# A change to a kernel

A Trainium2 kernel in Tile. Each change is traced through the code before it is run; then its result is given, and at the end why.

## The inputs

From the reference program:

~~~python
D_MODEL = 1024
BATCH = 1
SEQ = 128
DEPTH = 1
DEC_BATCH = 1
DEC_SEQ = 1024
PAST_LEN = 256
GRID_W = 64
EPS = 1e-6
A_HEADS = 4
A_HEAD_DIM = 128
A_WIDTH = A_HEADS * A_HEAD_DIM
CHUNK = 128
MLA_HEADS = 4
QK_NOPE = 128
QK_ROPE = 64
V_HEAD = 128
B_WIDTH = MLA_HEADS * V_HEAD
Q_RANK = 256
KV_RANK = 128
AXIS_PAIRS = QK_ROPE // 4
ROPE_THETA = 10000.0
Q_BLOCK = 128
ATTN_SCALE = 1.0 / math.sqrt(QK_NOPE + QK_ROPE)
IN_WIDTHS = (A_WIDTH, A_WIDTH, A_WIDTH, Q_RANK, KV_RANK, QK_ROPE, B_WIDTH)
IN_WIDTH = 3 * A_WIDTH + Q_RANK + KV_RANK + QK_ROPE + B_WIDTH
MIX_WIDTH = A_WIDTH + B_WIDTH
kernel_name = 'hymba_chunkmlp_mla_diffusion_step'
_drawn_inputs = setup_inputs
def setup_inputs(seed: int = 0) -> dict:
    key = jax.random.key(seed)
    ks = jax.random.split(key, 20)
    def nrm(k, shape, scale=1.0):
        return jax.random.normal(k, shape, jnp.float32) * scale
    return {
        'x_prompt': nrm(ks[0], (BATCH, SEQ, D_MODEL)),
        'x_sample': nrm(ks[1], (DEC_BATCH, DEC_SEQ, D_MODEL)),
        'cache_ckv': nrm(ks[2], (DEC_BATCH, DEPTH, PAST_LEN, KV_RANK)),
        'cache_krope': nrm(ks[3], (DEC_BATCH, DEPTH, PAST_LEN, QK_ROPE)),
        'c': nrm(ks[4], (DEC_BATCH, D_MODEL)),
        'c_ctx': nrm(ks[5], (D_MODEL,)),
        'norm_g': 1.0 + nrm(ks[6], (DEPTH, D_MODEL), 0.02),
        'w_ada': nrm(ks[7], (DEPTH, D_MODEL, 3 * D_MODEL), D_MODEL ** -0.5),
        'b_ada': nrm(ks[8], (DEPTH, 3 * D_MODEL), 0.01),
        'w_in': nrm(ks[9], (DEPTH, D_MODEL, IN_WIDTH), D_MODEL ** -0.5),
        'w_s': nrm(ks[10], (DEPTH, A_HEADS, CHUNK, CHUNK), CHUNK ** -0.5),
        'b_s': nrm(ks[11], (DEPTH, A_HEADS, CHUNK), 0.02),
        'g_v': 1.0 + nrm(ks[12], (DEPTH, A_HEADS, A_HEAD_DIM), 0.02),
        'q_norm_g': 1.0 + nrm(ks[13], (DEPTH, Q_RANK), 0.02),
        'w_uq': nrm(ks[14], (DEPTH, Q_RANK, MLA_HEADS * (QK_NOPE + QK_ROPE)), Q_RANK ** -0.5),
        'kv_norm_g': 1.0 + nrm(ks[15], (DEPTH, KV_RANK), 0.02),
        'w_ukv': nrm(ks[16], (DEPTH, KV_RANK, MLA_HEADS * (QK_NOPE + V_HEAD)), KV_RANK ** -0.5),
        'w_o': nrm(ks[17], (DEPTH, MIX_WIDTH, D_MODEL), MIX_WIDTH ** -0.5),
        'final_g': 1.0 + nrm(ks[18], (D_MODEL,), 0.02),
    }
def setup_inputs(seed=0):
    import zlib
    import numpy as np
    out = dict(_drawn_inputs(seed))
    spreads = {}
    factors = {'cache_ckv': 7.759,
     'cache_krope': 8.0,
     'norm_g': 3.154,
     'b_ada': 5.478,
     'b_s': 65.832,
     'g_v': 73.047,
     'q_norm_g': 23.493,
     'kv_norm_g': 22.283,
     'final_g': 23.186}
    for name, (base, spread) in spreads.items():
        noise = np.random.default_rng([zlib.crc32(name.encode()), seed]).standard_normal(out[name].shape)
        drawn = base * np.exp(spread * noise) if base else spread * noise
        out[name] = __import__('jax').numpy.asarray(drawn.astype(out[name].dtype))
    for name, factor in factors.items():
        out[name] = (out[name] * factor).astype(out[name].dtype)
    return out
~~~

## The kernel

This version passes the check below. Parts that the changes do not touch are left out, as marked.

~~~python
import math
from contextlib import ExitStack
import concourse.bass as bass
import concourse.tile as tile
from concourse import mybir
from concourse.masks import make_identity
from concourse._compat import with_exitstack
F32 = mybir.dt.float32
F32R = mybir.dt.float32r
BF16 = mybir.dt.bfloat16
I32 = mybir.dt.int32
AF = mybir.ActivationFunctionType
ALU = mybir.AluOpType
AX = mybir.AxisListType
PSUM = bass.MemoryType.PSUM
P = 128
NT = 9
NS = 8
NK = 8
GW = 3 * P
EPS = 1e-6
ATTN_SCALE = 1.0 / math.sqrt(192.0)
CTX0 = 9 * P
def f32(ap):
    return ap.bitcast(F32)
@with_exitstack
def tile_hymba_step(ctx: ExitStack, tc: tile.TileContext, I, O):
    nc = tc.nc
    V, S, G, T = nc.vector, nc.scalar, nc.gpsimd, nc.tensor
    def opened(name, bufs=1, space=None, side=None):
        kw = dict(name=name, bufs=bufs, reuse_waits="tile")
        if space is not None:
            kw["space"] = space
        if side is not None:
# ... lines 35 to 39 left out
    def lo_of(lo, src, hi):
        V.tensor_tensor(lo, src, f32(hi), op=ALU.subtract)
    def pool_copy(out, in_):
        G.tensor_scalar(out, in_, 1.0, 0.0, op0=ALU.mult, op1=ALU.add)
    def rsqrt(pool, v, n, tag):
# ... lines 45 to 47 left out
        V.tensor_scalar(t.bitcast(I32), v.bitcast(I32), 1, None, op0=ALU.logical_shift_right)
        V.tensor_scalar(r.bitcast(I32), t.bitcast(I32), -1, 0x5F3759DF, op0=ALU.mult, op1=ALU.add)
        V.tensor_scalar(w, v, -0.5, None, op0=ALU.mult)
        for _ in range(3):
            if n == 1:
                V.scalar_tensor_tensor(t, r, r, w, op0=ALU.mult, op1=ALU.mult)
            else:
                V.tensor_tensor(t, r, r, op=ALU.mult)
                V.tensor_tensor(t, t, w, op=ALU.mult)
            V.scalar_tensor_tensor(r, t, 1.5, r, op0=ALU.add, op1=ALU.mult)
        return r
    def mean_eps(pool, ssq, n, width, tag):
        v = pool.tile([P, n], F32, tag=f"{tag}v", name=f"{tag}v")
        V.tensor_scalar(v, ssq, 1.0 / width, EPS, op0=ALU.mult, op1=ALU.add)
        return v
    def passes3(ps, terms):
        n = len(terms)
        for j, (wh, wl, xh, xl) in enumerate(terms):
# ... lines 66 to 71 stand in the diff
    c_sm, sm = opened("sm", bufs=2, side="right")
    c_pt, pst = opened("pst", bufs=2, space=PSUM)
    c_pa, psa = opened("psa", bufs=6, space=PSUM)
    ident = pc.tile([P, P], F32, tag="ident", name="ident")
    make_identity(nc, ident)
    ones = pc.tile([P, P], F32, tag="ones", name="ones")
    V.memset(ones, 1.0)
    cst = pc.tile([P, 64], F32, tag="cst", name="cst")
    nc.sync.dma_start(cst, I["cst"])
    condT = cst[:, 0:16].rearrange("p (c k) -> p c k", c=2)
    normg = cst[:, 16:24]
    badaT = cst[:, 24:48].rearrange("p (k j) -> p k j", j=3)
    gvT = cst[:, 48:52]
    qgT = cst[:, 52:54]
    cs = pc.tile([P, 2, 8], F32, tag="cs", name="cs")
    S.activation(cs, condT, AF.Silu)
    at = pc.tile([P, 8, 2, 2], F32, tag="at", name="at")
    gbias = pc.tile([P, 8], F32, tag="gbias", name="gbias")
    V.scalar_tensor_tensor(gbias, badaT[:, :, 1], 1.0, normg, op0=ALU.add, op1=ALU.mult)
    c_gd, gd = opened("gd", space=bass.MemoryType.DRAM)
    gdram = gd.tile([4, 512], F32, tag="gdram", name="gdram")
    scl = pc.tile([P, NT], F32, tag="scl", name="scl")
    nscl = pc.tile([P, NT], F32, tag="nscl", name="nscl")
    mixA = mx.tile([P, 4, NT * P], F32, tag="mixA", name="mixA")
# ... lines 96 to 99 left out
    def slot(i, name, shape, dt=F32):
        return (va if i < 8 else vb).tile([P] + shape, dt, tag=f"S{i}", name=name)
    hh, hl = {}, {}
    for k in range(NK):
        for g in range(3):
            hh[k, g] = ht.tile([P, GW], F32R, tag=f"hh{k}{g}", name=f"hh{k}{g}")
            hl[k, g] = ht.tile([P, GW], F32R, tag=f"hl{k}{g}", name=f"hl{k}{g}")
    wvr, xt = {}, {}
    wvh, wvl, wqh, wql = {}, {}, {}, {}
    def load_wv(k):
        wvr[k] = w1.tile([P, 512], F32, tag="wr", name=f"wvr{k}", bufs=2)
        nc.sync.dma_start(wvr[k], I["w_v"][k])
    def load_x(t, i):
        xt[t] = slot(i, f"x{t}", [1024])
        nc.sync.dma_start(xt[t], I["x"][t])
    def load_x_aside(t, c0):
        xt[t] = mixA[:, :, c0 : c0 + 256]
        nc.sync.dma_start(xt[t], I["x"][t].rearrange("p (h c) -> p h c", h=4))
# ... lines 118 to 123 left out
    def normalise(ts_, first=False):
        n = len(ts_)
        ssq = vb.tile([P, 3], F32, tag="ssq", name=f"ssq{ts_[0]}", bufs=2)
        for j, t in enumerate(ts_):
# ... lines 128 to 133 left out
        for j, t in enumerate(ts_):
            if first and j == 2:
                V.tensor_scalar(xt[t], xt[t], r[:, j : j + 1], None, op0=ALU.mult)
            elif first and j == 1:
                G.tensor_scalar(xt[t], xt[t], r[:, j : j + 1], 0.0, op0=ALU.mult, op1=ALU.add)
            else:
                S.activation(xt[t], xt[t], AF.Copy, scale=r[:, j : j + 1])
    def split_w1(k, raw, n, pre):
        h_ = w1.tile([P, n], F32R, tag=f"wh{k}", name=f"{pre}h{k}")
        l_ = w1.tile([P, n], F32R, tag=f"wl{k}", name=f"{pre}l{k}")
        pool_copy(h_, raw)
        G.tensor_tensor(l_, raw, f32(h_), op=ALU.subtract)
        return h_, l_
    NDVE = 6
    def matvec(acc, chunk, cond, k0=0, ndve=8, fold_rows=True):
        n = len(chunk)
        for i in range(n):
            kk = k0 + i
            sc = cs[:, cond, kk : kk + 1]
            if kk == 0:
                V.tensor_scalar(acc, chunk[i], sc, None, op0=ALU.mult)
            elif kk < ndve:
                V.scalar_tensor_tensor(acc, chunk[i], sc, acc, op0=ALU.mult, op1=ALU.add)
            else:
                S.activation(chunk[i], chunk[i], AF.Copy, scale=sc)
                if kk > ndve and fold_rows:
                    G.tensor_tensor(chunk[ndve - k0], chunk[ndve - k0], chunk[i], op=ALU.add)
    def load_ada(k, cond, slots):
        out = []
        for hf_ in range(2):
            ch = slot(slots[hf_], f"ada{k}{cond}{hf_}", [4, 256])
            nc.sync.dma_start(ch, I["ada_ss"][k][:, hf_ * 4 : hf_ * 4 + 4, :])
            out += [ch[:, i, :] for i in range(4)]
        return out
    def acc_tile(name):
        return va.tile([P, 256], F32, tag="acc", name=name, bufs=2)
    def mod_pe(parts, ps, rhs=None):
        n = len(parts)
        for c in range(2):
            for j, part in enumerate(parts):
                r = ones[:, 0:1] if rhs is None else rhs[j]
                T.matmul(ps[:, c : c + 1], part[:, c * P : (c + 1) * P], r, start=j == 0, stop=j == n - 1)
    def mod_act(k, cond, ps):
        S.activation(at[:, k, cond, 0:1], ps[:, 0:1], AF.Identity, bias=badaT[:, k, 0:1])
        S.activation(at[:, k, cond, 1:2], ps[:, 1:2], AF.Identity, bias=gbias[:, k : k + 1], scale=normg[:, k : k + 1])
    def transposes(k, ts_, ps):
        for j, t in enumerate(ts_):
            T.transpose(ps[:, j * P : (j + 1) * P], x_block(t, k), ident)
    def modulate(k, g, c0, c1, ps, cond):
        w = c1 - c0
        hf = va.tile([P, GW], F32, tag="hf", name=f"hf{k}{g}{c0}", bufs=3)
        S.activation(hh[k, g][:, c0:c1], ps, AF.Identity, bias=at[:, k, cond, 0:1], scale=at[:, k, cond, 1:2])
        S.activation(hf[:, :w], ps, AF.Identity, bias=at[:, k, cond, 0:1], scale=at[:, k, cond, 1:2])
        lo_of(hl[k, g][:, c0:c1], hf[:, :w], hh[k, g][:, c0:c1])
    def v_terms(k, t, acc):
        g, j = t // 3, t % 3
        sl = slice(j * P, (j + 1) * P)
        a, b = hh[k, g][:, sl], hl[k, g][:, sl]
        T.matmul(acc, a, wvh[k], start=k == 0, stop=False)
        T.matmul(acc, a, wvl[k], start=False, stop=False)
        T.matmul(acc, b, wvh[k], start=False, stop=k == NK - 1)
    ada = {}
    def stage_h(k, g):
        ts_ = [3 * g, 3 * g + 1, 3 * g + 2][: 3 if g < 2 else 2]
        w = len(ts_) * P
        ps = pst.tile([P, 512], F32, tag="t", name=f"xT{k}{g}")
# ... lines 200 to 202 left out
    def load_k(k):
        if k < NK:
            ada[k] = load_ada(k, 0, ADA[k % 3])
            load_wv(k)
# ... lines 207 to 210 left out
    def load_w2(i):
        w2raw[i] = slot(4 + i % 2, f"w2r{i}", [8, P])
        nc.sync.dma_start(w2raw[i], I["w_t"][i])
    def split_w2(i):
# ... lines 215 to 217 left out
        pool_copy(w2hi[i], w2raw[i])
        lo_of(w2lo[i], w2raw[i], w2hi[i])
# ... lines 220 to 222 left out
    def ctx_load(j):
# ... lines 224 to 226 left out
        nc.sync.dma_start(chalf[j], I["ada_ss"][j // 2][:, (j % 2) * 4 : (j % 2) * 4 + 4, :])
    def ctx_sum(k):
        acc = acc_tile(f"acc{k}1")
        for j in (2 * k, 2 * k + 1):
            rows = [chalf[j][:, i, :] for i in range(4)]
            matvec(acc, rows, 1, 4 * (j % 2), NDVE)
        def fin():
            ps = psa.tile([P, 512], F32, tag="acc", name=f"cps{k}")
            mod_pe([acc, rows[NDVE - 4]], ps[:, 0:2])
            mod_act(k, 1, ps[:, 0:2])
# ... lines 237 to 240 left out
    xps = {}
    def square(eng, t, out):
        junk = vb.tile([P, 1024], BF16, tag="junk", name=f"junk{t}")
        if eng is S:
# ... lines 245 to 247 left out
    def scale_x(eng, t, r):
        if eng is S:
            S.activation(xt[t], xt[t], AF.Copy, scale=r)
        elif eng is G:
            G.tensor_scalar(xt[t], xt[t], r, 0.0, op0=ALU.mult, op1=ALU.add)
        else:
            V.tensor_scalar(xt[t], xt[t], r, None, op0=ALU.mult)
    def first_stats(ts_, engs):
        ssq = vb.tile([P, 3], F32, tag="ssq", name=f"ssq{ts_[0]}", bufs=2)
        for j, t in enumerate(ts_):
            square(engs[j], t, ssq[:, j : j + 1])
        return rsqrt(vb, mean_eps(vb, ssq, 3, 1024.0, "x3"), 3, "x3")
    def h_pe(k, g):
        xps[k, g] = pst.tile([P, 512], F32, tag="t", name=f"xT{k}{g}")
        transposes(k, [3 * g, 3 * g + 1, 3 * g + 2], xps[k, g])
    def h_ev(k, g):
        modulate(k, g, 0, GW, xps[k, g][:, :GW], 0)
    def direct(k):
        mod_pe(ada[k], xps[k, 0][:, 384:386], [cs[:, 0, kk : kk + 1] for kk in range(8)])
    def v_block(k, ts_):
        for t in ts_:
            v_terms(k, t, vacc[t])
    engines = {mybir.EngineType.PE, mybir.EngineType.Activation, mybir.EngineType.DVE, mybir.EngineType.Pool}
    with tc.manual_schedule(engines=engines):
        warm = psa.tile([P, 512], F32, tag="acc", name="warm")
        for _ in range(22):
            T.matmul(warm[:, 0:P], ident, ones, start=True, stop=True)
        for t in (0, 1, 2):
            load_x(t, 6 + t)
        load_k(0)
        for t in (3, 4, 5):
            load_x(t, 6 + t)
        load_k(1)
        for t in range(6):
            vacc[t] = psa.tile([P, 512], F32, tag="acc", name=f"vacc{t}")
        r0 = first_stats([0, 1, 2], (S, V, S))
        for j, eng in enumerate((S, G, V)):
            scale_x(eng, j, r0[:, j : j + 1])
        wvh[0], wvl[0] = split_w1(0, wvr[0], 512, "v")
        xps[0, 0] = pst.tile([P, 512], F32, tag="t", name="xT00")
        direct(0)
        transposes(0, [0, 1, 2], xps[0, 0])
        mod_act(0, 0, xps[0, 0][:, 384:386])
        load_k(2)
        ssq1 = vb.tile([P, 3], F32, tag="ssq", name="ssq3", bufs=2)
        square(V, 3, ssq1[:, 0:1])
        square(V, 4, ssq1[:, 1:2])
        h_ev(0, 0)
        square(S, 5, ssq1[:, 2:3])
        r1 = rsqrt(vb, mean_eps(vb, ssq1, 3, 1024.0, "x3"), 3, "x3")
        v_block(0, (0, 1, 2))
        h_pe(1, 0)
        direct(1)
        for j, eng in enumerate((S, G, V)):
            scale_x(eng, 3 + j, r1[:, j : j + 1])
        wvh[1], wvl[1] = split_w1(1, wvr[1], 512, "v")
        h_pe(0, 1)
        mod_act(1, 0, xps[1, 0][:, 384:386])
        h_ev(0, 1)
        h_ev(1, 0)
        h_pe(1, 1)
        h_ev(1, 1)
        v_block(0, (3, 4, 5))
        sums = {}
        def rows_lo(k):
            sums[k] = acc_tile(f"acc{k}0")
            matvec(sums[k], ada[k][:4], 0)
        def rows_hi(k):
            matvec(sums[k], ada[k][4:], 0, 4)
            wvh[k], wvl[k] = split_w1(k, wvr[k], 512, "v")
        rows_lo(2)
        rows_hi(2)
        for k in range(2, NK):
            load_k(k + 1)
            h_pe(k, 0)
            v_block(k - 1, (0, 1, 2))
            mod_pe([sums[k]], xps[k, 0][:, 384:386])
            h_pe(k, 1)
            v_block(k - 1, (3, 4, 5))
            if k + 1 < NK:
                rows_lo(k + 1)
            mod_act(k, 0, xps[k, 0][:, 384:386])
            h_ev(k, 0)
            if k + 1 < NK:
                rows_hi(k + 1)
            h_ev(k, 1)
            if k == 6:
                load_x_aside(6, 6 * P)
                load_x_aside(7, 3 * P)
                nc.sync.dma_start(wsT, I["wsT"])
                nc.sync.dma_start(bsb, I["b_s"].broadcast_to([P, 512]))
                nc.sync.dma_start(kvg, I["kv_g"].broadcast_to([P, P]))
        v_block(NK - 1, range(6))
    normalise([6, 7])
    ctx_load(0)
    ctx_load(1)
    load_w2(0)
    load_w2(1)
    for j in range(2, 6):
        ctx_load(j)
    gv = {}
    def v_post(ts_):
        n = len(ts_)
        ssv = vb.tile([P, 3, 4], F32, tag="ssv", name=f"ssv{ts_[0]}", bufs=2)
        for j, t in enumerate(ts_):
            gv[t] = vb.tile([P, 4, P], F32, tag="gv", name=f"gv{t}", bufs=3)
            S.activation(gv[t], vacc[t].rearrange("p (h d) -> p h d", h=4), AF.Gelu_apprx_tanh)
            sq = vb.tile([P, 4, P], F32, tag="junk", name=f"sq{t}")
            G.tensor_tensor(sq, gv[t], gv[t], op=ALU.mult)
            V.tensor_reduce(ssv[:, j, :], sq, axis=AX.X, op=ALU.add)
# ... lines 358 to 360 left out
        for j, t in enumerate(ts_):
            rb = r[:, 4 * j : 4 * j + 4].unsqueeze(2).broadcast_to([P, 4, P])
            G.tensor_tensor(gv[t], gv[t], rb, op=ALU.mult)
    def chunk_mix(t):
        ps = pst.tile([P, 512], F32, tag="t", name=f"mixp{t}")
        for h in range(4):
            T.matmul(ps[:, h * P : (h + 1) * P], gv[t][:, h, :], wsT[:, h, :], start=True, stop=True)
        for h in range(4):
            V.scalar_tensor_tensor(
                mixA[:, h, t * P : (t + 1) * P], ps[:, h * P : (h + 1) * P], gvT[:, h : h + 1], bsb[:, h, :],
                op0=ALU.mult, op1=ALU.add,
# ... lines 372 to 374 left out
    for t in (6, 7):
        vacc[t] = psa.tile([P, 512], F32, tag="acc", name=f"vacc{t}")
    csum = {}
    for k in range(1, NK + 1):
        if k < NK:
# ... lines 380 to 399 left out
    for i in range(2):
        nc.sync.dma_start(xt[8][i], I["x"][8][:, i * 512 : (i + 1) * 512])
    def channels(i, g, between=None):
        blk, h = divmod(i, 4)
        ps = psa.tile([P, 512], F32, tag="acc", name=f"tp{i}{g}")
        passes3(ps[:, :GW], [(w2hi[i][:, k, :], w2lo[i][:, k, :], hh[k, g], hl[k, g]) for k in range(NK)])
        gc = slice(g * GW, (g + 1) * GW)
        if blk == 2:
            S.activation(mixB[:, h, gc], ps[:, :GW], AF.Silu)
        else:
            tmp = va.tile([P, GW], F32, tag="hf", name=f"tmp{i}{g}", bufs=3)
            S.activation(tmp, ps[:, :GW], AF.Gelu_apprx_tanh if blk == 0 else AF.Silu)
            if between is not None:
                between()
            G.tensor_tensor(mixA[:, h, gc], mixA[:, h, gc], tmp, op=ALU.mult)
    def ctx_h(k):
        ps = pst.tile([P, 512], F32, tag="t", name=f"xT8{k}")
        transposes(k, [8], ps)
        modulate(k, 2, 2 * P, 3 * P, ps[:, :P], 1)
    def normalise8():
# ... lines 420 to 423 left out
        V.tensor_tensor(ssq[:, 0:1], ssq[:, 0:1], ssq[:, 1:2], op=ALU.add)
        r = rsqrt(vb, mean_eps(vb, ssq[:, 0:1], 1, 1024.0, "x1"), 1, "x1")
        for i in range(2):
            S.activation(xt[8][i], xt[8][i], AF.Copy, scale=r)
    normalise8()
    for n, (i, g) in enumerate(((0, 0), (0, 1), (1, 0), (1, 1), (2, 0), (2, 1))):
        k = (3, 4, 5, None, 6, 7)[n]
        if k is not None:
# ... lines 432 to 451 left out
    vacc[8] = psa.tile([P, 512], F32, tag="acc", name="vacc8")
    for k in range(NK):
# ... lines 454 to 462 left out
    mixB = mb.tile([P, 4, NT * P], F32, tag="mixB", name="mixB")
    c_vg, vg = opened("vg", side="left")
    def gate_sums(j):
        out = [vg.tile([P, 256], F32, tag="accg", name=f"accg{j}{cond}", bufs=4) for cond in range(2)]
        for hf_ in range(2):
            ch = vg.tile([P, 4, 256], F32, tag="ada", name=f"adag{j}{hf_}", bufs=2)
            nc.sync.dma_start(ch, I["ada_g"][j][:, 4 * hf_ : 4 * hf_ + 4, :])
            for cond in range(2):
                matvec(out[cond], [ch[:, i, :] for i in range(4)], cond, 4 * hf_)
        gbrow[j] = vg.tile([1, 512], F32, tag="gbrow", name=f"gbrow{j}")
        nc.sync.dma_start(gbrow[j], I["b_gate"][j : j + 1, :])
        return out
    gbrow = {}
    def gate_row(j, accs_):
        ps = pst.tile([P, 512], F32, tag="t", name=f"gps{j}")
        for cond in range(2):
            T.matmul(ps[0:1, cond * 256 : cond * 256 + 256], ones[:, 0:1], accs_[cond], start=True, stop=True)
        row = vg.tile([1, 512], F32, tag="grow", name=f"grow{j}")
        V.tensor_tensor(row, ps[0:1, :], gbrow[j], op=ALU.add)
        nc.sync.dma_start(gdram[j : j + 1, :], row)
    held = None
    for i in range(3, 12):
# ... lines 485 to 487 left out
        for g in range(3):
# ... lines 489 to 491 left out
            if g == 0 and held is not None:
                gate_row(i - 5, held)
        held = gs
        if i >= 4:
            k = i - 4
            raw = w1.tile([P, 512], F32, tag="wr", name=f"wqr{k}", bufs=2)
            nc.sync.dma_start(raw[:, :448], I["w_q"][k])
            wqh[k], wql[k] = split_w1(k, raw[:, :448], 448, "q")
    closed(c_vg)
    closed(c_va)
    c_zp, zp = opened("zp", side="right")
    zt = {}
    cqh = zp.tile([P, 2, NT * P], F32R, tag="cqh", name="cqh")
    cql = zp.tile([P, 2, NT * P], F32R, tag="cql", name="cql")
    wfh = zp.tile([P, 2, 4, P], F32R, tag="wfh", name="wfh")
    wfl = zp.tile([P, 2, 4, P], F32R, tag="wfl", name="wfl")
    wrh = zp.tile([P, 2, 256], F32R, tag="wrh", name="wrh")
# ... lines 509 to 514 stand in the diff
        raw = w1.tile([P, 512], F32, tag="wr", name=f"fr{h}", bufs=2)
        nc.sync.dma_start(raw[:, :384], I["w_qk"][h])
        ps = pst.tile([P, 512], F32, tag="t", name=f"fold{h}")
        for q in range(2):
            T.matmul(ps[:, q * P : (q + 1) * P], raw[:, q * P : (q + 1) * P], raw[:, 256:384], start=True, stop=True)
        for q in range(2):
            src = ps[:, q * P : (q + 1) * P]
            S.activation(wfh[:, q, h, :], src, AF.Copy, scale=qgT[:, q : q + 1])
            V.scalar_tensor_tensor(wfl[:, q, h, :], src, qgT[:, q : q + 1], f32(wfh[:, q, h, :]), op0=ALU.mult, op1=ALU.subtract)
    for h in range(4):
        fold(h)
    rraw = w1.tile([P, 512], F32, tag="wr", name="rraw", bufs=2)
    nc.sync.dma_start(rraw, I["w_uqr"])
    for q in range(2):
        src = rraw[:, q * 256 : (q + 1) * 256]
        S.activation(wrh[:, q, :], src, AF.Copy, scale=qgT[:, q : q + 1])
        V.scalar_tensor_tensor(wrl[:, q, :], src, qgT[:, q : q + 1], f32(wrh[:, q, :]), op0=ALU.mult, op1=ALU.subtract)
    kvn = zp.tile([P, NT, P], F32, tag="kvn", name="kvn")
    krd = zp.tile([P, NT, 2, 64], F32, tag="krd", name="krd")
    def z_stats(t, ps):
        zt[t] = zp.tile([P, 448], F32, tag="z", name=f"z{t}", bufs=2)
# ... lines 536 to 540 left out
        S.copy(zs, ps[:, :448])
        v = sm.tile([P, 2], F32, tag="zv", name=f"zv{t}")
        V.tensor_scalar(v[:, 0:1], ssz[:, 0:1], 1.0 / 256.0, EPS, op0=ALU.mult, op1=ALU.add)
        V.tensor_scalar(v[:, 1:2], ssz[:, 1:2], 1.0 / 128.0, EPS, op0=ALU.mult, op1=ALU.add)
# ... lines 545 to 547 left out
        V.scalar_tensor_tensor(kvn[:, t, :], zs[:, 256:384], r[:, 1:2], kvg, op0=ALU.mult, op1=ALU.mult)
        kr = zs[:, 384:448]
        if t < NS:
            t1 = sm.tile([P, 64], F32, tag="kr1", name=f"kr1{t}")
            t2 = sm.tile([P, 64], F32, tag="kr2", name=f"kr2{t}")
            G.tensor_tensor(t1, kr, rope[:, 0, t, :], op=ALU.mult)
            G.tensor_tensor(t2[:, 0:32], kr[:, 32:64], rope[:, 1, t, 0:32], op=ALU.mult)
            G.tensor_tensor(t2[:, 32:64], kr[:, 0:32], rope[:, 1, t, 32:64], op=ALU.mult)
            G.tensor_tensor(krd[:, t, 0, :], t1, t2, op=ALU.add)
            G.tensor_tensor(krd[:, t, 1, :], t1, t2, op=ALU.add)
        else:
            G.tensor_copy(krd[:, t, 0, :], kr)
            G.tensor_copy(krd[:, t, 1, :], kr)
            nc.sync.dma_start(O["new_ckv"], kvn[:, t, :])
            nc.sync.dma_start(O["new_krope"], kr)
    def cq_transpose(t):
        ps = pst.tile([P, 512], F32, tag="t", name=f"cqT{t}")
        for q in range(2):
            T.transpose(ps[:, q * P : (q + 1) * P], zt[t][:, q * P : (q + 1) * P], ident)
        src = ps[:, 0:256].rearrange("p (q c) -> p q c", q=2)
        dh = cqh[:, :, t * P : (t + 1) * P]
        S.copy(dh, src)
        lo_of(cql[:, :, t * P : (t + 1) * P], src, dh)
    for t in range(NT):
        g, j = t // 3, t % 3
        sl = slice(j * P, (j + 1) * P)
        ps = psa.tile([P, 512], F32, tag="acc", name=f"zacc{t}")
        for k in range(NK):
            a, b = hh[k, g][:, sl], hl[k, g][:, sl]
            T.matmul(ps[:, :448], a, wqh[k], start=k == 0, stop=False)
            T.matmul(ps[:, :448], a, wql[k], start=False, stop=False)
            T.matmul(ps[:, :448], b, wqh[k], start=False, stop=k == NK - 1)
# ... lines 580 to 582 left out
    cq_transpose(NT - 1)
    closed(c_w1)
    closed(c_ht)
    c_kv, kv = opened("kv", side="left")
    c_q2, qp2 = opened("q2", side="left")
    c_q1, qp1 = opened("q1", side="left")
    c_q0, qp0 = opened("q0", side="left")
    qpool = {0: qp0, 1: qp1, 2: qp2}
    kch = kv.tile([P, 11 * P], F32R, tag="kch", name="kch")
    kcl = kv.tile([P, 11 * P], F32R, tag="kcl", name="kcl")
    krh = kv.tile([P, 11 * P], F32R, tag="krh", name="krh")
    krl = kv.tile([P, 11 * P], F32R, tag="krl", name="krl")
    vh = kv.tile([P, 11, P], F32R, tag="vh", name="vh")
    vl = kv.tile([P, 11, P], F32R, tag="vl", name="vl")
    qnh, qnl, qr = {}, {}, {}
    def q_alloc(g):
        q = qpool[g].tile([P, 4, 4, GW], F32R, tag="q", name=f"q{g}")
        qnh[g], qnl[g], qr[g] = q[:, 0], q[:, 1], q[:, 2:4]
    def q_nope(g, h):
# ... lines 602 to 631 stand in the diff
                c0 = (2 * s_ + pr) * P
                T.transpose(tp[:, c0 : c0 + P], src[:, 2 * pr : 2 * pr + 2, :].rearrange("p h r -> p (h r)"), ident)
        n = len(srcs)
# ... lines 635 to 679 stand in the diff
    closed(c_pa)
    c_at, ap_ = opened("at", side="right")
    c_po, pso = opened("pso", bufs=1, space=PSUM)
# ... lines 683 to 713 stand in the diff
        su = sm.tile([P, 2], F32, tag="su", name=f"su{t}{h}", bufs=3)
        rs = sm.tile([P, 1], F32, tag="rs", name=f"rs{t}{h}", bufs=3)
        e = ap_.tile([P, 1280], F32, tag="e", name=f"e{t}{h}", bufs=6)
        es[t, h] = e
        def start():
            V.tensor_reduce(m[:, 0:1], lat_, axis=AX.X, op=ALU.max)
        def shift():
            V.tensor_reduce(m[:, 1:2], con_, axis=AX.X, op=ALU.max)
            V.scalar_tensor_tensor(nb, m[:, 0:1], m[:, 1:2], nscl[:, t : t + 1], op0=ALU.max, op1=ALU.mult)
            later(0.6, exps)
            later(1.3, lambda: spare_lo(1))
        def exps():
            for i, (src, sl) in enumerate(((con_, slice(1024, 1280)), (lat_, slice(0, 1024)))):
                S.activation(e[:, sl], src, AF.Exp, bias=nb, scale=scl[:, t : t + 1], accum_out=su[:, i : i + 1])
            later(1.9, divide)
        def divide():
            V.tensor_tensor(rs, su[:, 0:1], su[:, 1:2], op=ALU.add)
            V.reciprocal(rs, rs)
            G.tensor_scalar(e, e, rs, 0.0, op0=ALU.mult, op1=ALU.add)
            made.add(("e", t, h))
# ... lines 734 to 736 left out
    def logits(ps, qs, sl):
        qh_, ql_, qr_ = qs
        T.matmul(ps, qh_, kch[:, sl], start=True, stop=False)
        T.matmul(ps, qh_, kcl[:, sl], start=False, stop=False)
        T.matmul(ps, ql_, kch[:, sl], start=False, stop=False)
        T.matmul(ps, qr_, krh[:, sl], start=False, stop=False)
        T.matmul(ps, qr_, krl[:, sl], start=False, stop=True)
    def score_steps(t, h):
        g, j = t // 3, t % 3
        sl = slice(j * P, (j + 1) * P)
        a, b = qnh[g][:, h, sl], qnl[g][:, h, sl]
        unrot = qr[g][:, 1, h, sl]
        c_ = s2[:, h % 2, :]
        rot = qr[g][:, 0, h, sl]
        cell = {}
        def lat(half):
            if half == 0:
                cell["s"] = pss.tile([P, 2, 512], F32, tag="s1", name=f"s1{t}{h}", bufs=2)
            logits(cell["s"][:, half, :], (a, b, rot), slice(half * 512, half * 512 + 512))
            if half == 1:
                cell["start"], cell["shift"] = softmax(t, h, cell["s"].rearrange("p a c -> p (a c)"), c_)
                later(1.2, cell["start"])
        def con():
            logits(c_, (a, b, unrot), slice(CTX0, CTX0 + 256))
            later(0.7, cell["shift"])
        return [(1.08, lambda: lat(0)), (1.08, lambda: lat(1)), (0.55, con)]
    otile = {}
    def value_steps(t, pr):
# ... lines 765 to 769 left out
        def cols(i):
            return (2 * i, 2 * i + 1)
        def tr(i):
            need(*[("e", t, h) for h in hs])
            ps = pst.tile([P, 512], F32, tag="t", name=f"pT{t}{pr}_{i}")
            w = 0
            for c in cols(i):
                for h in hs:
                    T.transpose(ps[:, w : w + P], es[t, h][:, c * P : (c + 1) * P], ident)
                    w += P
            ph = ap_.tile([P, 512], F32R, tag="ph", name=f"ph{t}{pr}_{i}", bufs=4)
            pl = ap_.tile([P, 512], F32R, tag="pl", name=f"pl{t}{pr}_{i}", bufs=4)
            later(0.5, lambda: S.copy(ph[:, :w], ps[:, :w]))
            def low():
                lo_of(pl[:, :w], ps[:, :w], ph[:, :w])
                made.add(("p", t, pr, i))
# ... lines 786 to 788 left out
            later(1.15, low)
            pts[i] = (ph, pl)
        def av(i):
            need(("p", t, pr, i))
# ... lines 793 to 796 left out
            for x, c in enumerate(cols(i)):
                kt, sl = kts[c], slice(x * 256, x * 256 + 256)
                T.matmul(o, vh[:, kt, :], ph[:, sl], start=c == 0, stop=False)
                T.matmul(o, vh[:, kt, :], pl[:, sl], start=False, stop=False)
                T.matmul(o, vl[:, kt, :], ph[:, sl], start=False, stop=c == n - 1)
        cell = {}
        def fin1():
            cell["os"] = ap_.tile([P, 256], F32, tag="os", name=f"os{t}{pr}", bufs=2)
            def out():
                S.copy(cell["os"], otile[t][:, pr * 256 : pr * 256 + 256])
                made.add(("o", t, pr))
            later(0.1, out)
        def fin2():
            need(("o", t, pr))
            ps = pst.tile([P, 512], F32, tag="t", name=f"at{t}{pr}")
            for x, h in enumerate(hs):
                T.matmul(ps[:, x * P : (x + 1) * P], wuv[:, h, :], cell["os"][:, x * P : (x + 1) * P], start=True, stop=True)
            d = mixB[:, hs[0] : hs[1] + 1, t * P : (t + 1) * P]
            later(0.6, lambda: V.tensor_tensor(d, d, ps[:, :256].rearrange("p (h c) -> p h c", h=2), op=ALU.mult))
        return ns, tr, av, fin1, fin2
    def merged(a, b):
        ta, tb = sum(x for x, _ in a) or 1.0, sum(x for x, _ in b) or 1.0
        ia = ib = 0
        da = db = 0.0
        while ia < len(a) or ib < len(b):
            if ib >= len(b) or (ia < len(a) and da / ta <= db / tb):
                da += a[ia][0]
                run(a[ia])
                ia += 1
            else:
                db += b[ib][0]
                run(b[ib])
# ... lines 829 to 831 left out
    def split_job(hi, lo, key):
        def low():
            lo()
            made.add(key)
        def high():
            hi()
            later(1.6, lambda: los.append(low))
        his.append(high)
    def spare_hi(n):
        for _ in range(min(n, len(his))):
            his.pop(0)()
    def spare_lo(n):
        for _ in range(min(n, len(los))):
            los.pop(0)()
    loads = []
    raw_free = [True]
    def wo_piece(k, hi, lo):
        woh[k], wol[k] = hi, lo
        loads.append((k, hi, lo))
        next_load()
    def next_load():
        if not loads or (loads[0][0] < 5 and not raw_free[0]):
            return
        k, hi, lo = loads.pop(0)
# ... lines 856 to 860 left out
        nc.sync.dma_start(r, I["w_o"][k])
        def low(c_):
            lo_of(lo[:, c_], r[:, c_], hi[:, c_])
# ... lines 864 to 866 left out
        def ready():
            for i in range(2):
                c_ = slice(i * 512, i * 512 + 512)
                split_job(lambda c_=c_: pool_copy(hi[:, c_], r[:, c_]), lambda c_=c_: low(c_), ("w", k, i))
        later(3.5, ready)
        next_load()
    def wo_need(k):
        while not made.issuperset((("w", k, 0), ("w", k, 1))):
            if los:
                spare_lo(1)
            elif waiting:
                now_, (due, fn) = now[0], waiting.pop(0)
                now[0] = due
                fn()
                now[0] = now_
# ... lines 882 to 884 left out
    def own_steps():
        sl, ks = slice(2 * P, 3 * P), slice(NS * P, NT * P)
        four = lambda ap: ap.rearrange("p (h c) -> p h c", h=4)
        cell = {}
        def score():
            ps = cell["s"] = pso.tile([P, 512], F32, tag="o", name="s8")
            for h in range(4):
                logits(ps[:, h * P : (h + 1) * P], (qnh[2][:, h, sl], qnl[2][:, h, sl], qr[2][:, 1, h, sl]), ks)
            later(1.3, shift)
        def shift():
# ... lines 895 to 899 left out
            V.tensor_scalar(nb, m, nscl[:, NS : NS + 1], None, op0=ALU.mult)
            for h in range(4):
                c_ = slice(h * P, (h + 1) * P)
                S.activation(e[:, c_], cell["s"][:, c_], AF.Exp, bias=nb[:, h : h + 1], scale=scl[:, NS : NS + 1], accum_out=su[:, h : h + 1])
            later(2.0, divide)
        def divide():
# ... lines 906 to 908 left out
            G.tensor_tensor(e4, e4, rs.unsqueeze(2).broadcast_to([P, 4, P]), op=ALU.mult)
            made.add("e8")
        def tr():
            need("e8")
            ps = pst.tile([P, 512], F32, tag="t", name="pT8")
            for h in range(4):
                T.transpose(ps[:, h * P : (h + 1) * P], cell["e"][:, h * P : (h + 1) * P], ident)
            cell["ph"] = ap_.tile([P, 512], F32R, tag="ph", name="ph8", bufs=4)
            cell["pl"] = ap_.tile([P, 512], F32R, tag="pl", name="pl8", bufs=4)
            later(0.5, lambda: S.copy(cell["ph"], ps))
            def low():
                lo_of(cell["pl"], ps, cell["ph"])
                made.add("p8")
            later(1.15, low)
        def av():
            need("p8")
            o = cell["o"] = pso.tile([P, 512], F32, tag="o", name="o8")
            T.matmul(o, vh[:, NS, :], cell["ph"], start=True, stop=False)
            T.matmul(o, vh[:, NS, :], cell["pl"], start=False, stop=False)
            T.matmul(o, vl[:, NS, :], cell["ph"], start=False, stop=True)
            cell["os"] = cell["e"][:, 512:1024]
            def out():
                S.copy(cell["os"], o)
                made.add("o8")
            later(0.8, out)
        def up():
            need("o8")
            ps = pst.tile([P, 512], F32, tag="t", name="at8")
            for h in range(4):
                T.matmul(ps[:, h * P : (h + 1) * P], wuv[:, h, :], cell["os"][:, h * P : (h + 1) * P], start=True, stop=True)
            d = mixB[:, :, NS * P : NT * P]
            later(1.0, lambda: V.tensor_tensor(d, d, four(ps), op=ALU.mult))
        return [(1.1, score), (0.45, tr), (0.65, av), (0.85, up)]
    heads = [(t, h) for t in range(NS) for h in range(4)]
    pairs = [(t, p_) for t in range(NS) for p_ in range(2)]
# ... lines 944 to 946 left out
    def advance(steps, drain=False):
        while len(items) > (0 if drain else LAG):
            it, i, last = items.pop(0)
            steps.append((0.65, lambda it=it, i=i: it[2](i)))
            while done:
                steps.append((0.45, done.pop(0)))
            if last:
                steps.append((0.0, it[3]))
# ... lines 955 to 968 left out
    with tc.manual_schedule(engines=engines):
        mh, ml, xr, wps = {}, {}, {}, {}
        tail = []
        def mix_tiles(t):
            mh[t] = wo.tile([P, 8, P], F32R, tag="mh", name=f"mh{t}", bufs=2)
            ml[t] = wo.tile([P, 8, P], F32R, tag="ml", name=f"ml{t}", bufs=2)
            sl = slice(t * P, (t + 1) * P)
# ... lines 976 to 990 left out
        own = own_steps()
# ... lines 992 to 1043 left out
    def finish(t, parts, last=False):
# ... lines 1045 to 1048 left out
        for j, (ps, c0, c1) in enumerate(parts):
# ... lines 1050 to 1074 left out
    for n, t in enumerate(worder):
# ... lines 1076 to 1080 left out
        parts = []
# ... lines 1082 to 1152 left out
def kernel(**inputs):
# ... lines 1154 to 1157 left out
    I = {k: nc.dram_tensor(f"in_{k}", v.shape, mybir.dt.from_np(v.dtype), kind="ExternalInput").ap() for k, v in lay.items()}
    O = {k: nc.dram_tensor(f"out_{k}", s, F32, kind="ExternalOutput").ap() for k, s in _OUTS.items()}
    with tile.TileContext(nc) as tc, tc.manual_schedule(engines=_ORDERED):
# ... lines 1161 to 1169 left out
~~~

## The check

Each version is built for the chip and then run in the instruction-level simulator with its race detector on. The run must end, and the outputs must be finite and agree with the reference within bounds. A version can fail by a data race, a semaphore race, a deadlock, NaN or inf, wrong values, a read of memory that it has not written, or a refusal by the build. The simulator fills memory that was never written with NaN and refuses most reads of bytes that still belong to an earlier tile. Tile gives a tile its slot at its first write; tiles of one tag take their slots in the order in which the code first writes them, while other ready work may be reordered; a deadlock over slots is found when the kernel is built.

## Change 1, to the kernel above

~~~diff
--- before.py
+++ after.py
@@ -66,6 +66,31 @@
             T.matmul(ps, wh, xh, start=j == 0, stop=False)
             T.matmul(ps, wh, xl, start=False, stop=False)
             T.matmul(ps, wl, xh, start=False, stop=j == n - 1)
+    now = [0.0]
+    waiting = []
+    def later(dt, fn):
+        waiting.append((now[0] + dt, fn))
+        waiting.sort(key=lambda w: w[0])
+    def catch_up(until):
+        at_ = now[0]
+        while waiting and waiting[0][0] <= until:
+            due, fn = waiting.pop(0)
+            now[0] = due
+            fn()
+        now[0] = at_
+    made = set()
+    def need(*keys):
+        at_ = now[0]
+        while waiting and not made.issuperset(keys):
+            due, fn = waiting.pop(0)
+            now[0] = due
+            fn()
+        now[0] = at_
+        assert made.issuperset(keys), keys
+    def run(step):
+        catch_up(now[0])
+        step[1]()
+        now[0] += step[0]
     c_pc, pc = opened("pc", side="right")
     c_mx, mx = opened("mx", side="right")
     c_mc, mc = opened("mc", side="right")
@@ -509,6 +534,8 @@
     wrl = zp.tile([P, 2, 256], F32R, tag="wrl", name="wrl")
     rope = zp.tile([P, 2, NS, 64], F32, tag="rope", name="rope")
     nc.sync.dma_start(rope, I["rope"])
+    ctxr = zp.tile([P, 3, 256], F32, tag="ctxr", name="ctxr")
+    nc.sync.dma_start(ctxr, I["ctx"])
     wuv = pc.tile([P, 4, P], F32, tag="wuv", name="wuv")
     nc.sync.dma_start(wuv, I["w_uv"])
     def fold(h):
@@ -602,30 +629,38 @@
         ps = psa.tile([P, 512], F32, tag="acc", name=f"qn{g}{h}")
         gc = slice(g * GW, (g + 1) * GW)
         passes3(ps[:, :GW], [(wfh[:, q, h, :], wfl[:, q, h, :], cqh[:, q, gc], cql[:, q, gc]) for q in range(2)])
-        S.copy(qnh[g][:, h, :], ps[:, :GW])
-        lo_of(qnl[g][:, h, :], ps[:, :GW], qnh[g][:, h, :])
+        later(1.05, lambda: S.copy(qnh[g][:, h, :], ps[:, :GW]))
+        later(1.6, lambda: lo_of(qnl[g][:, h, :], ps[:, :GW], qnh[g][:, h, :]))
+    rot = {}
     def q_rope(t):
-        g, j = t // 3, t % 3
         ps = psa.tile([P, 512], F32, tag="acc", name=f"qr{t}")
         sl = slice(t * P, (t + 1) * P)
         passes3(ps[:, :256], [(cqh[:, q, sl], cql[:, q, sl], wrh[:, q, :], wrl[:, q, :]) for q in range(2)])
-        p4 = ps[:, :256].rearrange("p (h r) -> p h r", h=4)
-        un = zp.tile([P, 4, 64], F32, tag="qun", name=f"qun{t}", bufs=2)
-        S.copy(un, p4)
-        srcs = [un]
-        if t < NS:
+        un = zp.tile([P, 4, 64], F32, tag="qun", name=f"qun{t}", bufs=3)
+        rot[t] = [un]
+        def raw():
+            S.copy(un, ps[:, :256].rearrange("p (h r) -> p h r", h=4))
+            if t == NS:
+                made.add(("r", t))
+                return
             r1 = zp.tile([P, 4, 64], F32, tag="qr1", name=f"qr1{t}", bufs=2)
             r2 = zp.tile([P, 4, 64], F32, tag="qr2", name=f"qr2{t}", bufs=2)
+            rot[t] = [r1, un]
             cb = rope[:, 0, t, :].unsqueeze(1).broadcast_to([P, 4, 64])
             sb = rope[:, 1, t, :].unsqueeze(1).broadcast_to([P, 4, 64])
-            V.tensor_tensor(r1, p4, cb, op=ALU.mult)
+            if R1POOL:
+                G.tensor_tensor(r1, un, cb, op=ALU.mult)
+            else:
+                V.tensor_tensor(r1, ps[:, :256].rearrange("p (h r) -> p h r", h=4), cb, op=ALU.mult)
             G.tensor_tensor(r2[:, :, 0:32], un[:, :, 32:64], sb[:, :, 0:32], op=ALU.mult)
             G.tensor_tensor(r2[:, :, 32:64], un[:, :, 0:32], sb[:, :, 32:64], op=ALU.mult)
             G.tensor_tensor(r1, r1, r2, op=ALU.add)
-            srcs = [r1, un]
-        return srcs
-    def q_rope_T(t, srcs):
+            made.add(("r", t))
+        later(0.75, raw)
+    def q_rope_T(t):
+        need(("r", t))
         g, j = t // 3, t % 3
+        srcs = rot[t]
         tp = pst.tile([P, 512], F32, tag="t", name=f"qrT{t}")
         for s_, src in enumerate(srcs):
             for pr in range(2):
@@ -635,45 +670,53 @@
         sl = slice(j * P, (j + 1) * P)
         d5 = qr[g].rearrange("p s (a b) t -> p s a b t", b=2)
         src = tp[:, : n * 256].rearrange("p (s a t) -> p s a t", s=n, a=2)
-        for par in range(2):
+        def part(par):
             own = slice(64 * par, 64 * par + 64)
             oth = slice(64 - 64 * par, 128 - 64 * par)
-            S.copy(d5[own, 2 - n :, :, par, sl], src[own])
-            V.tensor_tensor(d5[oth, 2 - n :, :, par, sl], src[own], f32(d5[own, 2 - n :, :, par, sl]), op=ALU.subtract)
-    def keys(t0, n):
-        for kind in range(2):
-            ps = pst.tile([P, 512], F32, tag="t", name=f"kT{t0}{kind}")
-            for i in range(n):
-                src = kvn[:, t0 + i, :] if kind == 0 else krd[:, t0 + i, :, :].rearrange("p a r -> p (a r)")
-                T.transpose(ps[:, i * P : (i + 1) * P], src, ident)
-            sl = slice(t0 * P, (t0 + n) * P)
-            dh, dl = (kch, kcl) if kind == 0 else (krh, krl)
-            S.copy(dh[:, sl], ps[:, : n * P])
-            lo_of(dl[:, sl], ps[:, : n * P], dh[:, sl])
-        pool_copy(vh[:, t0 : t0 + n, :], kvn[:, t0 : t0 + n, :])
-        lo_of(vl[:, t0 : t0 + n, :], kvn[:, t0 : t0 + n, :], vh[:, t0 : t0 + n, :])
-    ctxr = zp.tile([P, 3, 256], F32, tag="ctxr", name="ctxr")
-    nc.sync.dma_start(ctxr, I["ctx"])
-    for i, (dh, dl) in enumerate(((kch[:, CTX0:], kcl[:, CTX0:]), (krh[:, CTX0:], krl[:, CTX0:]),
-                                  (vh[:, 9:, :].rearrange("p a r -> p (a r)"), vl[:, 9:, :].rearrange("p a r -> p (a r)")))):
-        pool_copy(dh, ctxr[:, i, :])
-        lo_of(dl, ctxr[:, i, :], dh)
+            later(0.0, lambda: S.copy(d5[own, 2 - n :, :, par, sl], src[own]))
+            later(0.6, lambda: V.tensor_tensor(d5[oth, 2 - n :, :, par, sl], src[own], f32(d5[own, 2 - n :, :, par, sl]), op=ALU.subtract))
+        later(0.5, lambda: part(0))
+        later(1.0, lambda: part(1))
+    def keys(t0, n, kind):
+        ps = pst.tile([P, 512], F32, tag="t", name=f"kT{t0}{kind}")
+        for i in range(n):
+            src = kvn[:, t0 + i, :] if kind == 0 else krd[:, t0 + i, :, :].rearrange("p a r -> p (a r)")
+            T.transpose(ps[:, i * P : (i + 1) * P], src, ident)
+        sl = slice(t0 * P, (t0 + n) * P)
+        dh, dl = (kch, kcl) if kind == 0 else (krh, krl)
+        later(0.5, lambda: S.copy(dh[:, sl], ps[:, : n * P]))
+        later(1.1, lambda: lo_of(dl[:, sl], ps[:, : n * P], dh[:, sl]))
+        if kind == 0:
+            vs_ = slice(t0, t0 + n)
+            later(0.0, lambda: pool_copy(vh[:, vs_, :], kvn[:, vs_, :]))
+            later(1.5, lambda: lo_of(vl[:, vs_, :], kvn[:, vs_, :], vh[:, vs_, :]))
+    context = [(kch[:, CTX0:], kcl[:, CTX0:]), (krh[:, CTX0:], krl[:, CTX0:]),
+               (vh[:, 9:, :].rearrange("p a r -> p (a r)"), vl[:, 9:, :].rearrange("p a r -> p (a r)"))]
+    def context_keys(i):
+        dh, dl = context[i]
+        later(0.0, lambda: pool_copy(dh, ctxr[:, i, :]))
+        later(0.8, lambda: lo_of(dl, ctxr[:, i, :], dh))
     for g in range(3):
         q_alloc(g)
-    pend = None
-    for g in range(3):
-        for h in range(4):
-            q_nope(g, h)
-            if h < 3:
-                nxt = (3 * g + h, q_rope(3 * g + h))
-                if pend is not None:
-                    q_rope_T(*pend)
-                pend = nxt
-        if g == 0:
-            keys(0, 4)
-            keys(4, 4)
-            keys(8, 1)
-    q_rope_T(*pend)
+    R1POOL = False
+    with tc.manual_schedule(engines=engines):
+        nopes = [(g, h) for g in range(3) for h in range(4)]
+        kparts = [(0, 4, 0), (0, 4, 1), (4, 4, 0), (4, 4, 1), (8, 1, 0), (8, 1, 1)]
+        run((0.96, lambda: q_nope(*nopes.pop(0))))
+        for t in range(NT + 2):
+            if t < NT:
+                run((0.64, lambda: q_rope(t)))
+            if 1 <= t < 4:
+                context_keys(t - 1)
+            if nopes:
+                run((0.96, lambda: q_nope(*nopes.pop(0))))
+            if kparts:
+                run((0.43, lambda: keys(*kparts.pop(0))))
+            if t >= 2:
+                run((0.43, lambda: q_rope_T(t - 2)))
+        while nopes:
+            run((0.96, lambda: q_nope(*nopes.pop(0))))
+        catch_up(1e9)
     warm_e = sm.tile([P, 1], F32, tag="warm", name="warm_e", bufs=1)
     tc.keep_in_program_order(S.activation(warm_e, ones[:, 0:1], AF.Exp))
     closed(c_zp)
@@ -683,31 +726,6 @@
     c_ps, pss = opened("pss", bufs=2, space=PSUM)
     es = {}
     s2 = pss.tile([P, 2, 256], F32, tag="s2", name="s2", bufs=1)
-    now = [0.0]
-    waiting = []
-    def later(dt, fn):
-        waiting.append((now[0] + dt, fn))
-        waiting.sort(key=lambda w: w[0])
-    def catch_up(until):
-        at_ = now[0]
-        while waiting and waiting[0][0] <= until:
-            due, fn = waiting.pop(0)
-            now[0] = due
-            fn()
-        now[0] = at_
-    made = set()
-    def need(*keys):
-        at_ = now[0]
-        while waiting and not made.issuperset(keys):
-            due, fn = waiting.pop(0)
-            now[0] = due
-            fn()
-        now[0] = at_
-        assert made.issuperset(keys), keys
-    def run(step):
-        catch_up(now[0])
-        step[1]()
-        now[0] += step[0]
     def softmax(t, h, lat_, con_):
         m = sm.tile([P, 2], F32, tag="m", name=f"m{t}{h}", bufs=3)
         nb = sm.tile([P, 1], F32, tag="nb", name=f"nb{t}{h}", bufs=3)
~~~

### Trace

1. The diff, hunk by hunk.
 - `now`, `waiting`, `later`, `catch_up`, `made`, `need`, `run` move up to before the pools. The last hunk removes them from their old place.
 - `ctxr` ([P,3,256] F32, pool zp) and its DMA move up beside `rope`.
 - `q_nope`: the ScalarE copy and the VectorE subtraction out of a psa tile (tag "acc", 6 buffers) are deferred by 1.05 and 1.6.
 - `q_rope`: evacuation moves into `raw`, deferred 0.75. Tag "qun" goes from 2 to 3 buffers; "qr1" and "qr2" stay at 2. `R1POOL` selects the engine for the r1 product.
 - `q_rope_T`: now calls `need(("r", t))` and takes `rot[t]`. Its evacuations of the pst tile (tag "t", 2 buffers) are deferred.
 - `keys` is called once per kind, with deferred evacuation. The context split becomes `context_keys(i)`.
 - The driver loop becomes a `tc.manual_schedule(engines=engines)` block that runs `q_rope_T` two iterations behind `q_rope`.

2. Names. Does a deferred lambda see a changed variable? `g`, `h`, `ps`, `gc` in `q_nope` are local to one call, and so are `t`, `un`, `ps`, `sl` in `q_rope`. `par`, `own`, `oth` are local to `part`, and `kind` and `t0` are parameters. `R1POOL` is assigned before `raw` can run. This suspicion closes: every closure holds its own call's values.

3. Operands. `raw` copies PSUM to SBUF on ScalarE. With `R1POOL = False` the r1 product is `V.tensor_tensor(r1, ps[:, :256]..., cb)`, with one PSUM input on VectorE, which is legal. The GpSimd operations of `raw` read `un`, `sb`, `r1` and `r2`, all in SBUF. The Trainium skill's PSUM page bars GpSimd from PSUM, and none of these touches it.

4. Coverage. `nopes` has 12 entries: one before the loop and 11 over t = 0..10. `kparts` has 6, for t = 0..5. `q_rope_T` covers 0..8 at t = 2..10, and contexts 0..2 go at t = 1..3. `catch_up(1e9)` empties `waiting`, nested entries included, because each is appended before the loop condition is tested again. Nothing is left unwritten.

5. Clock of the loop, from the step costs.
 - First nope: 0.00.
 - t=0: rope0 0.96, nope 1.60, keys#0 2.56.
 - t=1: rope1 2.99, nope 3.63, keys#1 4.59.
 - t=2: rope2 5.02, nope 5.66, keys#2 6.62, qT0 7.05.
 - t=3: rope3 7.48, nope 8.12, keys#3 9.08, qT1 9.51.

6. The psa tiles. Order of first writes: n0, r0, n1, r1, n2, r2, n3, r3, n4. n3 reuses n0's slot, whose VectorE reader is due at 1.6. r3 (7.48) reuses r0's slot, whose readers are due at 1.71. n4 (8.12) reuses n1's slot, whose VectorE reader is due at 3.2. All of these lie far back in each engine's order, so this tag is clear up to here.

7. The "qr1" tiles. `raw(t)` writes r1(t) on VectorE, and the last reader of r1(t) is the PE transpose in `q_rope_T(t)`. With 2 buffers, r1(t+2) needs r1(t)'s slot. `raw(2)` is due at 5.77 and qT0 is issued at 7.05. `raw(3)` is due at 8.23 and qT1 at 9.51. So the VectorE queue holds a write that waits on a PE instruction written later. Question: does that PE instruction need anything that stands behind the write on VectorE?

8. Case t=2. The pst tiles are first written in the order keys#0, keys#1, keys#2, qT0. keys#2 takes keys#0's slot, and its readers are due by 3.66. qT0 takes keys#1's slot: ScalarE at 5.09, VectorE `lo_of` at 4.59 + 1.1 = 5.69. That subtraction is 0.08 ahead of raw(2) at 5.77, so it precedes r1(2) on VectorE. qT0's sources, r1(0) and un(0), come from `raw(0)` at 1.71. qT0 can run and r1(2) is released. This trip closes.

9. Case t=3. qT0 at 7.05 registers `part(0)` at 7.55 and `part(1)` at 8.05. `part(0)` gives ScalarE at 7.55 and VectorE at 8.15. `part(1)` gives ScalarE at 8.05 and VectorE at 8.65. The call `catch_up(8.12)` before the nope runs part(1) with `now` = 8.05, which queues its subtraction for 8.65. The call `catch_up(9.08)` before keys#3 then emits, by due time: VectorE subtraction of part(0) at 8.15, `raw(3)` at 8.23, VectorE subtraction of part(1) at 8.65. On VectorE, the r1(3) write therefore stands before the last read of qT0's pst tile.

10. What each side waits for.
 - r1(3) needs a "qr1" slot. r1(2) holds one until qT2, and r1(1) holds the other until the PE transposes of qT1.
 - qT1 needs a "t" slot. keys#3 has taken the one keys#2 left (VectorE reader at 7.72, before 8.23), and keys#3's own VectorE reader is due at 10.18. The other slot holds qT0's tile, which VectorE releases only with the 8.65 subtraction, `V.tensor_tensor(d5[oth, ...], src[own], ...)`.
 - That subtraction stands behind r1(3) on VectorE.
 So r1(3) waits for qT1, qT1 for the subtraction, and the subtraction for r1(3).

11. Could something break the ring? The block names DVE and PE in `engines`, so both keep the written order. `need(("r", 1))` in qT1 finds its key made, so it pulls nothing forward, and it would act after raw(3) in any case. "qun" has three buffers, but that tag is not in the ring. With `R1POOL` true the write would stand on GpSimd, but it is set False, and VectorE queues are strict FIFO by the Trainium skill's PSUM page. The ring does not open.

12. Other places. The context splits write columns from CTX0 = 1152 of `kch` and `krh` and rows 9 on of `vh`, disjoint from `keys`, which ends at tile 8. `ctxr` is loaded before its first read. The moved helpers precede their later uses, and `now` merely starts later for the attention block.

13. Weighing. Values, operands and coverage hold. The slot ring at the third trip follows from fixed per-engine orders and two 2-buffer tags, so it does not depend on timing. The forecast is a deadlock over slots, found when the kernel is built.

Verdict before the run: it deadlocks (chance of passing: 7 in 100).

### Result

The version deadlocked.

~~~text
DeadlockException: Deadlock detected!
Tile qrT1_3371 (needed by I-3372, InstMatmult from kernel.py::668) is waiting for a slot of tag 't' of pool 'pst' (bufs=2); all of that tag's slots are held by kT41_3365, qrT0_3328.
Tile qr13_3357 (needed by I-3359, InstTensorTensor from kernel.py::654) is waiting for a slot of tag 'qr1' of pool 'zp' (bufs=2); all of that tag's slots are held by qr11_3280, qr12_3314.
If the tiles on a line above must be live at the same time, raise bufs= for their tag or give some of them another tag.
  line 1178, in kernel: with tile.TileContext(nc) as tc, tc.manual_schedule(engines=_ORDERED):
~~~

## Trying a fix

Trace steps 9 and 10 found this fault. The waiting `qr13` is their `r1(3)`, with `qr11` and `qr12` in both "qr1" buffers; the waiting `qrT1` is their `qT1`, with `kT41` (`keys#3`) and `qrT0` in both "t" buffers. The repair takes the early product off VectorE.

~~~diff
--- before.py
+++ after.py
@@ -699,5 +699,5 @@
     for g in range(3):
         q_alloc(g)
-    R1POOL = False
+    R1POOL = True
     with tc.manual_schedule(engines=engines):
         nopes = [(g, h) for g in range(3) for h in range(4)]
~~~

The write of `r1(3)` now waits on GpSimd, so VectorE reaches the 8.65 subtraction, which frees `qrT0`'s slot for `qrT1`. Recounting trips 2 to 7, no wait of `qT(t-2)` leads to GpSimd work behind `r1(t)`. The product reads `un` in SBUF. No buffer is added, so space stays as it is; a third "qr1" buffer would cost 1 KiB per partition. Left-out lines and faults hidden by the build error remain the risk. Chance of passing: 87 in 100.

The patched version passed the check.

The run confirms that, with the product on GpSimd, the build gets through ordering and the check passes; it was not run on a chip. It does not show whether a third "qr1" buffer would fit. The patch cures the fault for the check. It gives up VectorE's share of the rotation.

## Why change 1 failed

A slot's next first write must not stand, on its own engine, ahead of work that the slot's last reader needs, directly or through another tag. The rule follows from written order on each engine and slots given at first write. Before the change, the `r1` product was written as soon as `q_rope(t)` ran, and by then `q_rope_T(t-2)` had been written, with its evacuations at once. Two buffers sufficed.

On a chip. The build stops while the instructions are being ordered, so no program exists and nothing reaches a chip.

The trace in hindsight. The forecast was right, and step 10 decided it. The due times in steps 5, 8 and 9 recount correctly. One slip: step 13 says "The slot ring at the third trip"; the ring closes at t=3, which is the fourth trip of a loop that starts at 0. Step 11 rests the order on `engines` naming DVE and PE, an inference that the deadlock supports. It also names the way out, GpSimd for the `r1` product, and the patched version takes it and passes. Step 8's finding for t=2 holds too: the message shows `qrT0` and `qr12` already holding slots.

To carry over. When PSUM evacuations are deferred inside a manually ordered block, list each engine's emissions by due time. For every tile that reuses a slot, check that the last reader of the old tile does not depend on an instruction behind the new tile's first write, following the chain through all the limited tags involved.
